# A change to a kernel

A Trainium2 kernel in raw Bass. Each change is traced through the code before it is run; then its result is given, and at the end why.

## The inputs

From the reference program:

~~~python
D_MODEL = 2048
BATCH = 1
SEQ = 256
DEPTH = 1
MIX_WIDTH = D_MODEL
DA_WIDTH = MIX_WIDTH // 2
RW_WIDTH = MIX_WIDTH - DA_WIDTH
DA_HEADS = 8
DA_V_DIM = DA_WIDTH // DA_HEADS
DA_QK_DIM = DA_V_DIM // 2
RW_HEAD_SIZE = 64
RW_HEADS = RW_WIDTH // RW_HEAD_SIZE
RW_DECAY_LORA = 64
RW_A_LORA = 64
RW_GATE_LORA = 160
IN_COLS = 3 * DA_WIDTH + 3 * RW_WIDTH
Q_BLOCK = 128
N_GROUPS = 4
EXPERTS_PER_GROUP = 8
N_EXPERTS = N_GROUPS * EXPERTS_PER_GROUP
TOP_K_IN_GROUP = 2
D_EXPERT = 512
MOE_BLOCK = 128
NORM_EPS = 1e-6
LN_X_EPS = 64e-5
kernel_name = 'hybrid_diffattn_rwkv7_hmoe'
_drawn_inputs = setup_inputs
def setup_inputs(seed: int = 0) -> dict:
    key = jax.random.key(seed)
    keys = iter(jax.random.split(key, 48))
    def nrm(shape, scale):
        return scale * jax.random.normal(next(keys), shape, jnp.float32)
    def uni(shape, lo, hi):
        return jax.random.uniform(next(keys), shape, jnp.float32, lo, hi)
    L, D = DEPTH, D_MODEL
    return {
        'x': nrm((BATCH, SEQ, D), 1.0),
        'g_mix': 1.0 + nrm((L, D), 0.02),
        'w_in': nrm((L, D, IN_COLS), D ** -0.5),
        'w_out': nrm((L, MIX_WIDTH, D), MIX_WIDTH ** -0.5),
        'da_lambda_q1': nrm((L, DA_QK_DIM), 0.1),
        'da_lambda_k1': nrm((L, DA_QK_DIM), 0.1),
        'da_lambda_q2': nrm((L, DA_QK_DIM), 0.1),
        'da_lambda_k2': nrm((L, DA_QK_DIM), 0.1),
        'da_subln_g': 1.0 + nrm((L, DA_V_DIM), 0.02),
        'rw_mu_x': uni((L, 3, D), 0.0, 1.0),
        'rw_mu_rkv': uni((L, 3, RW_WIDTH), 0.0, 1.0),
        'rw_w0': uni((L, RW_WIDTH), -2.5, 0.5),
        'rw_w1': nrm((L, D, RW_DECAY_LORA), D ** -0.5),
        'rw_w2': nrm((L, RW_DECAY_LORA, RW_WIDTH), 0.3 * RW_DECAY_LORA ** -0.5),
        'rw_a0': nrm((L, RW_WIDTH), 0.1),
        'rw_a1': nrm((L, D, RW_A_LORA), D ** -0.5),
        'rw_a2': nrm((L, RW_A_LORA, RW_WIDTH), 0.5 * RW_A_LORA ** -0.5),
        'rw_g1': nrm((L, D, RW_GATE_LORA), D ** -0.5),
        'rw_g2': nrm((L, RW_GATE_LORA, RW_WIDTH), RW_GATE_LORA ** -0.5),
        'rw_k_k': 0.85 + nrm((L, RW_WIDTH), 0.02),
        'rw_k_a': 1.0 + nrm((L, RW_WIDTH), 0.02),
        'rw_r_k': nrm((L, RW_HEADS, RW_HEAD_SIZE), 0.1),
        'rw_ln_w': 1.0 + nrm((L, RW_WIDTH), 0.02),
        'rw_ln_b': nrm((L, RW_WIDTH), 0.01),
        'g_ffn': 1.0 + nrm((L, D), 0.02),
        'moe_w_group': nrm((L, D, N_GROUPS), D ** -0.5),
        'moe_b_group': nrm((L, N_GROUPS), 0.01),
        'moe_w_expert': nrm((L, D, N_EXPERTS), D ** -0.5),
        'moe_b_expert': nrm((L, N_GROUPS, EXPERTS_PER_GROUP), 0.01),
        'moe_w_gate': nrm((L, N_EXPERTS, D, D_EXPERT), D ** -0.5),
        'moe_w_up': nrm((L, N_EXPERTS, D, D_EXPERT), D ** -0.5),
        'moe_w_down': nrm((L, N_EXPERTS, D_EXPERT, D), D_EXPERT ** -0.5),
        'g_final': 1.0 + nrm((D,), 0.02),
    }
def setup_inputs(seed=0):
    import zlib
    import numpy as np
    out = dict(_drawn_inputs(seed))
    spreads = {}
    factors = {'rw_k_k': 29.907,
     'rw_k_a': 3.26,
     'rw_ln_w': 4.867,
     'rw_ln_b': 17.551,
     'moe_b_group': 24.093,
     'moe_b_expert': 15.145,
     'g_final': 7.539,
     'da_lambda_k1': 4.476,
     'da_lambda_q2': 4.53,
     'da_subln_g': 8.0,
     'g_ffn': 3.457}
    for name, (base, spread) in spreads.items():
        noise = np.random.default_rng([zlib.crc32(name.encode()), seed]).standard_normal(out[name].shape)
        drawn = base * np.exp(spread * noise) if base else spread * noise
        out[name] = __import__('jax').numpy.asarray(drawn.astype(out[name].dtype))
    for name, factor in factors.items():
        out[name] = (out[name] * factor).astype(out[name].dtype)
    return out
~~~

## The kernel

This version passes the check below. Parts that the changes do not touch are left out, as marked.

~~~python
import math
from contextlib import ExitStack
import concourse.bass as bass
from concourse import mybir
ALU = mybir.AluOpType
ACT = mybir.ActivationFunctionType
AX = mybir.AxisListType
F32 = mybir.dt.float32
I32 = mybir.dt.int32
P = 128
S = 256
D = 2048
TT = S // P
L = 64
NC = S // L
KT = D // P
CW = 512
MW = D // 2
MT = MW // P
QC = 3 * MW // MT
KQ = KT // 4
NE, NG, EG = 32, 4, 8
# ... lines 23 to 44 left out
def one(p):
    return slice(p, p + 1) if isinstance(p, int) else bass.ds(p, 1)
def bcast(ap, n):
    return ap.unsqueeze(2).broadcast_to([ap.shape[0], ap.shape[1], n])
def hybrid_layer(nc, x, g_mix, w_in, w_out, da_lambda_q1, da_lambda_k1, da_lambda_q2, da_lambda_k2, da_subln_g,
# ... lines 50 to 52 left out
    with ExitStack() as ctx:
# ... lines 54 to 57 left out
        ps = ctx.enter_context(nc.psum_tensor("ps", [P, 8, CW], F32))
# ... lines 59 to 61 left out
        oT = sb("oT", [P, KT, S])[:, :, :]
# ... lines 63 to 66 left out
        same64 = sb("same64", [P, P])
# ... lines 68 to 123 left out
        before = otok.rearrange("p a b -> p (a b)")[:, MW:MW + 4 * S].rearrange("p (a b) -> p a b", a=4)
# ... lines 125 to 131 left out
        amats, ARs, Kts, Bts, rkrs, tokss, TuFs = ([None, None] for _ in range(7))
        q = 0
        for par in range(2):
            amats[par], q = work(q, NC, 4, L)
        ARin, q = work(q, NC, 2, L)
        for par in range(2):
# ... lines 138 to 141 left out
        vst, q = work(q, S)
        assert q <= 5376
        spare = otok.rearrange("p a b -> p (a b)")
        for par in range(2):
# ... lines 146 to 152 left out
        m16, m32, m64, eye = same16[:, 0:L], same32[:, 0:L], cross64[:, 0:L], same16[:, L:P]
# ... lines 154 to 163 left out
        for par in range(2):
# ... lines 165 to 174 left out
        for par in range(2):
# ... lines 176 to 209 left out
        s_prA = sem("rkv_block_copied")
# ... lines 211 to 223 left out
        r_vst = sem("pair_v_staged")
        r_arc = sem("pair_factors_copied")
        r_sc = sem("pair_products_done")
        r_am = sem("pair_products_masked")
        r_bo = sem("pair_bonus_summed")
        r_bn = sem("pair_bonus_ready")
# ... lines 230 to 233 left out
        r_upv = sem("pair_inverse_step_added")
# ... lines 235 to 239 left out
        r_tk = sem("pair_turned")
        r_tka = sem("pair_token_major_ready")
        r_s = sem("pair_solve_done")
        r_sv = sem("pair_solve_copied_first_head")
        r_sw = sem("pair_solve_copied_second_head")
        r_y = sem("pair_outputs_done")
        r_yv = sem("pair_outputs_copied_first_head")
        r_yw = sem("pair_outputs_copied_second_head")
        s_pa = sem("qkv_block_projected")
        s_paA = sem("qkv_block_copied")
# ... lines 250 to 331 left out
        more, q = work(q, NE)
# ... lines 333 to 409 left out
        w_out_t = w_out.rearrange("a (k p) n -> p (a k) n", p=P)
        RW0 = 3 * MW
        RB = 3 * MW // CW
# ... lines 413 to 418 stand in the diff
            at = 0
            for v, n in group:
                if len(v.shape) == 3:
                    v = v.rearrange("a b c -> a (b c)")
                eng.dma_start(dst[at:at + n, :], v.rearrange("a (k p) -> (a k) p", p=P)).then_inc(s_rows, 16)
                at += n
        block = ctx.enter_context(nc.Block())
        @block.sync
        def _(sp):
            def load_rkv(n, first=False):
                for kq in range(4):
                    if not first:
# ... lines 431 to 445 left out
            with sp.Fori(0, MT) as p:
                for kq in range(4):
                    sp.wait_ge(s_free, p * 4 + (4 * RB + kq - 3))
# ... lines 449 to 458 left out
            sp.wait_ge(r_yv, MT + 1)
            sp.wait_ge(r_yw, MT + 1)
# ... lines 461 to 526 left out
        def _(pool):
# ... lines 528 to 552 left out
            own.mark(g.tensor_tensor(again[:, 0:P].rearrange("p (a b) -> p a b", a=2), causal[:, :, hi],
                                     same64[:, hi].unsqueeze(1).broadcast_to([P, 2, L]), ALU.mult))
            own.mark(g.tensor_tensor(cross64[:, :], same64[:, :], same32[:, :], ALU.subtract))
# ... lines 556 to 566 left out
            own.mark(g.tensor_tensor(fold32[:, :], fold32[:, :], ident[:, 96:128], ALU.add))
            own.join()
# ... lines 569 to 575 stand in the diff
                if n:
                    pool.wait_ge(r_y, n)
                g.tensor_copy(ARs[par], ARin).then_inc(r_arc, 1)
            def cross_blocks(n, par):
                pool.wait_ge(r_am, n * 4 + 4)
                for dst, m in ((C1, m32), (C2, m64)):
                    g.tensor_tensor(dst, amats[par][:, :, 0, :], m.unsqueeze(1).broadcast_to([P, NC, L]),
                                    ALU.mult).then_inc(r_c, 1)
            def shift_bonus(n):
                pool.wait_ge(r_bn, n + 1)
                at = projR[:, 2 * MT + n, :]
                g.tensor_scalar(at, at, col(V_LNB + n), None, ALU.add).then_inc(s_bg, 1)
            copy_factors(0, 0)
            pool.wait_ge(s_vmix, 1)
            g.tensor_copy(vst, projR[:, 2 * MT, :]).then_inc(r_vst, 1)
# ... lines 591 to 618 left out
        def _(pe):
# ... lines 620 to 651 left out
            def rkv_block(n, fold=False, outs=False):
                for kq in range(4):
# ... lines 654 to 657 left out
                    for c in range(4):
                        if kq == 0:
                            pe.wait_ge(s_prA, n * 4 + c + 1)
# ... lines 661 to 700 left out
            for half in range(2):
                for i in range(MT):
                    m, j, bank = 4 * half + i // 2, i % 2, (4 + i) % 8 if half == 0 else i
                    if half == 1:
                        pe.wait_ge(s_l3, i + 5)
                    elif i >= 4:
                        pe.wait_ge(s_prA, 4 * 4 + i - 3)
# ... lines 708 to 710 left out
                for i in range(4):
                    m, bank = 4 * half + i, 4 * (1 - half) + i
                    pe.wait_ge(s_l3, 12 * half + (i + 1))
                    mm(ps[:, bank, 0:S], g2a[:, m * P:(m + 1) * P], tga[:, :], start=True, stop=False)
                for i in range(4):
                    m, bank = 4 * half + i, 4 * (1 - half) + i
                    mm(ps[:, bank, 0:S], g2b[0:32, m * P:(m + 1) * P], tgb[0:32, :], start=False, stop=True).then_inc(s_l2, 1)
            rkv_block(4, outs=True)
            heads = [slice(0, L), slice(L, P)]
            def products(q, par):
                pe.wait_ge(r_prep, q + 1)
                for j in range(2):
                    for cc in range(2):
                        c = 2 * j + cc
                        for n, f in enumerate((Bts[par], Kts[par])):
                            for h, rows in enumerate(heads):
                                last = mm(ps[rows, 2 * h + j, cc * S + n * P:cc * S + (n + 1) * P], f[rows, c * L:(c + 1) * L],
# ... lines 728 to 745 stand in the diff
                    if n > 1:
                        pe.wait_ge(r_upv, q * 5 + (n - 1))
# ... lines 748 to 750 left out
                        each(Um, lambda rows, c: Tm[rows, c, :], L).then_inc(r_sq, 1)
                elif n in (4, 6):
# ... lines 753 to 776 stand in the diff
                        last = mm(ps[rows, 4 + h, S + c * L:S + (c + 1) * L], Kts[par][rows, c * L:(c + 1) * L],
                                  eye[rows, :], start=True, stop=True)
                last.then_inc(r_tk, 1)
            def solve(p, par, k):
                c, phase = k // 3, k % 3
                amat, AR, TuF = amats[par], ARs[par], TuFs[par]
# ... lines 783 to 797 stand in the diff
                    if c:
                        for h, rows in enumerate(heads):
                            last = mm(ps[rows, 4 + h, 0:L], AR[rows, c, 0, :], H[rows, :], start=False, stop=True)
                    last.then_inc(r_s, 1)
                elif phase == 1:
                    for h, rows in enumerate(heads):
                        last = mm(ps[rows, 4 + h, L:2 * L], TuF[rows, c, :], Rs[rows, :], start=True, stop=True)
                    last.then_inc(r_s, 1)
                else:
                    if c < NC - 1:
                        for h, rows in enumerate(heads):
                            mm(ps[rows, 4 + h, 2 * L:3 * L], tb[rows, :], SA[rows, :], start=True, stop=False)
                        if c:
                            for h, rows in enumerate(heads):
                                mm(ps[rows, 4 + h, 2 * L:3 * L], eye[rows, :], H[rows, :], start=False, stop=False)
                        for h, rows in enumerate(heads):
                            last = mm(ps[rows, 4 + h, 2 * L:3 * L], tk[rows, :], tv[rows, :], start=False, stop=True)
                        last.then_inc(r_s, 1)
                    for h, rows in enumerate(heads):
                        mm(ps[rows, 2 * h + 1, c * L:(c + 1) * L], tv[rows, :], amat[rows, c, 3, :], start=True, stop=False)
                    if c:
                        for h, rows in enumerate(heads):
                            mm(ps[rows, 2 * h + 1, c * L:(c + 1) * L], H[rows, :], AR[rows, c, 1, :], start=False, stop=False)
                    for h, rows in enumerate(heads):
# ... lines 822 to 829 stand in the diff
                    if kq == 0 and half == 0:
                        pe.wait_ge(s_paA, p * 3 + c + 2)
                        if p == 0 and c == 1:
# ... lines 833 to 838 stand in the diff
                    for k in (2 * half, 2 * half + 1):
                        last = mm(ps[:, 6 + (par + c) % 2, 0:S], wv[:, k, c * P:(c + 1) * P], xT[:, kq * KQ + k, :],
                                  start=(kq == 0 and k == 0), stop=(kq == 3 and k == KQ - 1))
                    if half == 1:
                        if c == 2:
                            last.then_inc(s_free, 1)
                        elif kq == 3:
                            last.then_inc(s_pa, 1)
            pe.sem_inc(r_y, 1)
            for i in range(16):
                c, kq = i // 4, i % 4
                if i == 2:
# ... lines 851 to 862 stand in the diff
                if kq == 0:
                    if c < 2:
                        pe.wait_ge(s_nst, c + 3)
                    else:
                        pe.wait_ge(s_prA, 4 * RB + c - 1)
# ... lines 868 to 873 left out
                elif kq == 3:
                    last.then_inc(s_pr, 1)
            pe.wait_ge(s_prA, 4 * RB + 3)
            def group_mean(m, bank, at):
                mm(ps[:, bank, at:at + S], same64[:, :], oT[:, MT + m, :], start=True, stop=True).then_inc(s_mean, 1)
# ... lines 879 to 908 stand in the diff
                    if t == 0:
                        pe.wait_ge(s_ring[s], uses)
                    wv = eslot[s].rearrange("p (k n) -> p k n", k=4)
                    for k in range(4):
                        last = mm(ps[:, 4 + t, :], oT[:, half * MT + 4 * u + k, t * P:(t + 1) * P], wv[:, k, :],
# ... lines 914 to 936 left out
            def scores(h):
                if h > 1:
                    pe.wait_ge(t_mx, h - 1)
                for c, rows in enumerate(heads):
                    bank = 2 * (h % 2) + c
# ... lines 942 to 958 left out
            pe.wait_ge(r_yv, MT + 1)
            pe.wait_ge(r_yw, MT + 1)
            group_mean(MT - 1, 2, 0)
            pe.wait_ge(s_paA, 3 * MT + 3)
# ... lines 963 to 1139 left out
        def _(act):
# ... lines 1141 to 1143 left out
            act.sem_inc(s_prA, 4)
            act.sem_inc(s_paA, 3)
# ... lines 1146 to 1165 left out
            def rkv_copies(n):
                for c in range(4):
# ... lines 1168 to 1171 left out
                    a.copy(projR[:, one(n * 4 + c), :], ps[:, c, 0:S]).then_inc(s_prA, 1)
# ... lines 1173 to 1178 left out
            a.copy(tta[64:128, :], ps[64:128, 4, 0:S]).then_inc(s_la, 1)
# ... lines 1180 to 1183 left out
            a.copy(tgp, ps[:, 6, 0:S]).then_inc(s_la, 1)
# ... lines 1185 to 1187 left out
            for half in range(2):
                for i in range(MT):
                    m, j, bank = 4 * half + i // 2, i % 2, (4 + i) % 8 if half == 0 else i
# ... lines 1191 to 1193 left out
                for i in range(4):
                    act.wait_ge(s_l2, 12 * half + (MT + i + 1))
                    a.copy(gate[:, 4 * half + i, :], ps[:, 4 * (1 - half) + i, 0:S]).then_inc(s_l3, 1)
# ... lines 1197 to 1200 left out
            second = slice(L, P)
            both = (slice(0, L), second)
            def exps(n):
                act.wait_ge(r_g, n + 1)
                a.activation(E2[:, :], Gs[:, :], ACT.Exp, scale=-1.0)
                a.activation(Gp[:, :], Gp[:, :], ACT.Exp)
                a.activation(Gs[:, :], Gs[:, :], ACT.Exp).then_inc(r_e, 1)
            def state_scales(par):
                a.activation(hscs[par], hsa, ACT.Exp).then_inc(r_h, 1)
            def power(q, n):
                act.wait_ge(r_sq, q * 4 + n + 1)
                width = (L, 2 * L, 2 * L)[n]
                a.copy(Wm[second, :, :], ps[second, 2, 0:NC * width].rearrange("p (c t) -> p c t", c=NC)[:, :, 0:L]).then_inc(r_sqa, 1)
            def merge(q, j):
                act.wait_ge(r_m, q * 2 + j + 1)
# ... lines 1216 to 1228 stand in the diff
            def last_block_copy(c):
                if c < 3:
                    act.wait_ge(s_pr, (RB - 1) * 3 + c + 1)
                else:
                    act.wait_ge(s_free, 4 * RB)
                a.copy(projR[:, (RB - 1) * 4 + c, :], ps[:, 6 + c % 2, 0:S]).then_inc(s_prA, 1)
            act.sem_inc(r_yw, 1)
            exps(0)
            state_scales(0)
            act.wait_ge(r_prep, 1)
            exps(1)
            state_scales(1)
            rkv_copies(4)
            last_block_copy(0)
            power(0, 0)
            power(0, 1)
# ... lines 1245 to 1253 stand in the diff
                c, phase = k // 3, k % 3
                act.wait_ge(r_s, p * 11 + k + 1)
                at = ps[second, 5, phase * L:(phase + 1) * L]
                if phase < 2:
                    a.copy((Rs, SA)[phase][second, :], at).then_inc(r_sw, 1)
                else:
                    a.activation(Hs[(c + 1) % 2][second, :], at, ACT.Copy, scale=hscs[par][second, c:c + 1]).then_inc(r_sw, 1)
            def qkv_copy(p, par, c):
                if c < 2:
                    act.wait_ge(s_pa, p * 2 + c + 1)
                else:
                    act.wait_ge(s_free, p * 4 + (4 * RB + 4))
                a.copy(projA[:, one(p * 3 + c), :], ps[:, 6 + (par + c) % 2, 0:S]).then_inc(s_paA, 1)
            def group_squares(m):
                act.wait_ge(s_cen, m + 1)
                a.activation(projR[:, m, :], oT[:, MT + m, :], ACT.Square).then_inc(s_csq, 1)
            def group_std(m):
# ... lines 1271 to 1305 stand in the diff
            def head_exps(h):
                act.wait_ge(t_mx, h + 1)
                pw, ssm = pws[h % 2], ssms[h % 2]
                for t, cs in enumerate((slice(0, P), slice(P, 3 * P))):
# ... lines 1310 to 1315 left out
            group_std(MT - 2)
            head_v(0)
            group_squares(MT - 1)
            group_std(MT - 1)
            head_exps(0)
            head_v(1)
            for h in range(MT):
                act.wait_ge(t_at, h + 1)
                a.copy(aT.rearrange("p a b -> p (a b)"), ps[:, 6, 0:3 * P]).then_inc(t_ata, 1)
# ... lines 1325 to 1342 left out
            for n in range(2 * D // CW):
# ... lines 1344 to 1349 left out
                a.copy(xtr[:, n % 2, :, :].rearrange("p a b -> p (a b)"), ps[:, n % 4, :]).then_inc(m_xa, 1)
# ... lines 1351 to 1357 left out
            def tokens(n):
                act.wait_ge(m_g, n + 1)
                a.copy(xg, ps[:, 0, :]).then_inc(m_xg, 1)
# ... lines 1361 to 1364 left out
            def turned_picks(b, rows=slice(0, P)):
                act.wait_ge(m_gt, b + 1)
                a.copy(pickT[rows, :, :].rearrange("p a b -> p (a b)"), ps[rows, 4, 0:S]).then_inc(m_gtc, 1)
# ... lines 1368 to 1378 left out
            def outputs(n, u):
                act.wait_ge(m_read, n * CHUNKS + CHUNKS)
                a.copy(yo[u * B:(u + 1) * B, 0, :], ps[0:B, 3, :])
                a.copy(yo[u * B:(u + 1) * B, 1, :], ps[B:2 * B, 3, :]).then_inc(m_ya, 1)
# ... lines 1383 to 1421 left out
        def _(dve):
# ... lines 1423 to 1468 left out
            def mix_block(n):
                dve.wait_ge(s_prA, 4 * n + 8)
# ... lines 1471 to 1489 left out
            def key_norms(m):
                dve.wait_ge(s_nst, m // 2 + 1)
                own.mark(v.tensor_scalar(tmp[:, m, :], tmp[:, m, :], 1e-12, None, ALU.max))
                own.join()
                own.mark(v.reciprocal(tmp[:, m, :], tmp[:, m, :]))
# ... lines 1495 to 1498 left out
            def mix_last(m):
                dve.wait_ge(s_prA, 4 * RB + m + 1)
                src, was = projR[:, 4 * (RB - 1) + m, :], before[:, 3, :]
                own.join()
                own.mark(v.tensor_tensor(was[:, 1:S], src[:, 0:S - 1], src[:, 1:S], ALU.subtract))
                own.mark(v.tensor_scalar(was[:, 0:1], src[:, 0:1], -1.0, None, ALU.mult))
                own.join()
                own.mark(v.scalar_tensor_tensor(src, was, col(V_MU + 4 * (RB - 1) + m), src, ALU.mult, ALU.add))
            def decay_sums(n, first=False):
                lwf = lw.rearrange("p a b -> p (a b)")
                at = slice(n * S, n * S + S) if isinstance(n, int) else bass.ds(n * S, S)
# ... lines 1510 to 1521 left out
            def plain_factors(n, par):
                Kt, Bt = Kts[par], Bts[par]
                ap_, rp, kp, kkp = asig[:, one(n), :], projR[:, one(n), :], projR[:, one(n + MT), :], kk[:, one(n), :]
                own.mark(v.tensor_scalar(Kt, ap_, pcol(vec, V_KA, n), pcol(small, 16, n), ALU.mult, ALU.add))
                own.mark(v.tensor_tensor(Bt, kkp, ap_, ALU.mult))
                own.join()
                own.mark(v.tensor_tensor(Kt, Kt, kp, ALU.mult))
                own.join()
                own.mark(v.scalar_tensor_tensor(rkrs[par], rp, pcol(vec, V_RK, n), Kt, ALU.mult, ALU.mult))
            def decayed_factors(n, par, first=False):
                Kt, Bt = Kts[par], Bts[par]
                rp, kkp = projR[:, one(n), :], kk[:, one(n), :]
                dve.wait_ge(r_e, n + 1)
                if not first:
                    dve.wait_ge(r_arc, n)
                by = lambda q: q.rearrange("p a (c t) -> p (a c) t", c=NC)
                own.mark(v.tensor_tensor(ARin[:, :, 1, :], by(rp), chunks(Gs[:, :]), ALU.mult))
                own.mark(v.scalar_tensor_tensor(ARin[:, :, 0, :], by(kkp), -1.0, chunks(Gp[:, :]), ALU.mult, ALU.mult))
                own.mark(v.tensor_tensor(Bt, Bt, E2[:, :], ALU.mult))
                own.mark(v.tensor_tensor(Kt, Kt, E2[:, :], ALU.mult))
                own.join()
# ... lines 1543 to 1550 stand in the diff
                                    ps[rows, 2 * h + j, :].rearrange("p (c t) -> p c t", c=4),
                                    mask2[rows, :, :].rearrange("p a t -> p (a t)").unsqueeze(1).broadcast_to([L, 4, 2 * L]),
                                    ALU.mult).then_inc(r_am, 1)
            def triangles(q, par):
                dve.wait_ge(r_am, q * 4 + 4)
                own.mark(v.tensor_tensor(Um, amats[par][:, :, 0, :], four(m16), ALU.mult))
                own.join()
# ... lines 1558 to 1579 stand in the diff
                if n:
                    add_half(1, right).then_inc(r_upv, 1)
            def inverse_step(q, n):
                if n == 2:
                    dve.wait_ge(r_sq, q * 4 + 4)
                else:
                    dve.wait_ge(r_up, q * 2 + 1)
                own.mark(add_half(0, plain))
                own.mark(add_half(1, plain))
                own.join()
                dve.sem_inc(r_upv, 1)
                v.transpose(Tu, Tm).then_inc(r_tu, 1)
            def whole_inverse(q, par):
                dve.wait_ge(r_up, q * 2 + 2)
                dve.wait_ge(r_tu, q * 2 + 2)
                for h, rows in enumerate((first, second)):
                    last = v.tensor_tensor(TuFs[par][rows, :, :], Tu[rows, :, :], plain(ps[rows, 2 * h, :]), ALU.add)
                last.then_inc(r_upv, 1)
            dve.sem_inc(r_yv, 1)
            key_norms(0)
            unit_keys(0)
            decay_sums(0, first=True)
            plain_factors(0, 0)
            decayed_factors(0, 0, first=True)
            key_norms(1)
            unit_keys(1)
            decay_sums(1)
            plain_factors(1, 1)
            key_norms(2)
            unit_keys(2)
            mix_block(4)
            own.join()
# ... lines 1612 to 1618 stand in the diff
            inverse_step(0, 2)
            decayed_factors(1, 1)
            inverse_step(0, 3)
            whole_inverse(0, 0)
            def centre(m, bank, at):
                dve.wait_ge(s_mean, m + 1)
                y = oT[:, MT + m, :]
                v.scalar_tensor_tensor(y, ps[:, bank, at:at + S], -1.0 / L, y, ALU.mult, ALU.add).then_inc(s_cen, 1)
            def variance(m, bank, at):
                dve.wait_ge(s_var, m + 1)
                v.tensor_scalar(projR[:, MT + m, :], ps[:, bank, at:at + S], 1.0 / L, 64e-5, ALU.mult, ALU.add).then_inc(s_vo, 1)
            def group_factors(m):
                dve.wait_ge(s_gsd, m + 1)
                own.mark(v.reciprocal(projR[:, MT + m, :], projR[:, MT + m, :]))
            def group_output(m):
                y = oT[:, MT + m, :]
                own.join()
                own.mark(v.tensor_tensor(y, y, projR[:, MT + m, :], ALU.mult))
                dve.wait_ge(s_bg, m + 1)
                own.join()
                own.mark(v.scalar_tensor_tensor(y, y, col(V_LNW + m), projR[:, 2 * MT + m, :], ALU.mult, ALU.add))
                own.join()
                v.tensor_tensor(y, y, gate[:, m, :], ALU.mult).then_inc(s_rw, 1)
            def solve_copy(p, par, k):
                c, phase = k // 3, k % 3
                dve.wait_ge(r_s, p * 11 + k + 1)
                at = ps[first, 4, phase * L:(phase + 1) * L]
                if phase < 2:
                    v.tensor_copy((Rs, SA)[phase][first, :], at).then_inc(r_sv, 1)
                else:
# ... lines 1649 to 1699 stand in the diff
                if t == 0:
                    dve.wait_ge(s_uo, j + 1)
                else:
                    dve.wait_ge(s_free, WO + 2 * j + 2)
                at = res[:, t, j * CW:(j + 1) * CW]
                v.tensor_tensor(at, at, ps[:, 4 + t, :], ALU.add).then_inc(s_uov, 1)
# ... lines 1706 to 1732 left out
            def head_output(h):
                dve.wait_ge(t_o, h + 1)
                v.tensor_copy(otok.rearrange("p (t h) d -> p t h d", t=TT)[:, :, h:h + 1, :],
                              ps[:, 7, 0:S].rearrange("p (t d) -> p t d", t=TT).unsqueeze(2)).then_inc(t_ov, 1)
# ... lines 1737 to 1771 left out
            for n in range(2 * D // CW):
# ... lines 1773 to 1777 left out
                at = res[:, t, j * CW:(j + 1) * CW]
                v.tensor_tensor(at, at, ps[:, 4 + t, :], ALU.add).then_inc(s_uov, 1)
# ... lines 1780 to 1782 left out
                v.tensor_tensor(xh[:, t, j * CW:(j + 1) * CW], at, gvec[:, j * CW:(j + 1) * CW], ALU.mult).then_inc(m_xh, 1)
# ... lines 1784 to 1829 left out
            def gate_picks(e0):
                for u in range(G4):
                    for t in range(TT):
                        v.tensor_scalar(pickg[:, t, u * B:(u + 1) * B], iota4[:, 0:B], slot[:, t, one(e0 + u)],
                                        gk[:, t, one(e0 + u)], ALU.is_equal, ALU.mult).then_inc(m_sg, 1)
# ... lines 1835 to 1842 left out
            def add(b):
                for t in range(TT):
                    for c in range(G4):
                        dve.wait_ge(m_sc, b * 8 + (4 * t + c + 1))
                        at = res[:, t, c * CW:(c + 1) * CW]
                        v.tensor_tensor(at, at, ps[:, 4 + c, :], ALU.add).then_inc(m_add, 1)
# ... lines 1849 to 1923 left out
            for t in range(TT):
# ... lines 1925 to 1929 left out
                for half in range(2):
                    at = hg[:, t, half * D // 2:(half + 1) * D // 2]
                    v.tensor_scalar(at, at, rs2[:, t:t + 1], None, ALU.mult).then_inc(m_fo, 1)
# ... lines 1933 to 1955 left out
~~~

## The check

Each version is built for the chip and then run in the instruction-level simulator with its race detector on. The run must end, and the outputs must be finite and agree with the reference within bounds. A version can fail by a data race, a semaphore race, a deadlock, NaN or inf, wrong values, a read of memory that it has not written, or a refusal by the build. The simulator fills memory that was never written with NaN and refuses most reads of bytes that still belong to an earlier tile.

## Change 1, to the kernel above

~~~diff
--- before.py
+++ after.py
@@ -413,6 +413,8 @@
         WO = 4 * RB + 4 * MT
         ROW_LOADS = 11
         DIST_STEPS = 2 + MT + 3
+        SOLVES = ((0, 1), (2,), (3, 4), (5, 6), (7,), (8,), (9,), (10,), (11,))
+        DENSE = (4, 2, 2, 3, 2, 3, 2, 3, 3)
         HALVES = (4, 6, 7, 9, 10, 12, 13, 14)
         xn = oT.rearrange("p k s -> p (k s)").rearrange("p (t d) -> p t d", t=TT)
         def load_rows(eng, dst, group):
@@ -569,7 +571,7 @@
             g.tensor_tensor(same16[:, hi], ident[:, lo], ident[:, hi], ALU.add).then_inc(s_mask, 1)
             def stage_v(n):
                 pool.wait_ge(r_prep, n + 1)
-                pool.wait_ge(r_tk, n * 2 - 1)
+                pool.wait_ge(r_tk, n * 3 - 1)
                 g.tensor_copy(vst, projR[:, n + 2 * MT, :]).then_inc(r_vst, 1)
             def copy_factors(n, par):
                 pool.wait_ge(r_prep, n + 1)
@@ -728,18 +730,25 @@
                                           ARin[rows, c, :, :], start=True, stop=True)
                                 if cc == 1 and n == 1:
                                     last.then_inc(r_sc, 1)
-            def bonus(q, par):
+            def bonus(q, par, bank, at):
                 pe.wait_ge(r_am, q * 4 + 4)
-                mm(ps[:, 0, 0:S], same64[:, :], rkrs[par], start=True, stop=True).then_inc(r_bo, 1)
+                mm(ps[:, bank, at:at + S], same64[:, :], rkrs[par], start=True, stop=True).then_inc(r_bo, 1)
             def each(lhs, rhs, width):
                 for c in range(NC):
                     for h, rows in enumerate(heads):
                         last = mm(ps[rows, 2 * h, c * width:(c + 1) * width], lhs[rows, c, :], rhs(rows, c), start=True, stop=True)
                 return last
+            def turn_in_halves(q, f):
+                for c in range(NC):
+                    for h, rows in enumerate(heads):
+                        last = mm(ps[rows, 2 * h, S + c * L:S + (c + 1) * L], f[rows, c * L:(c + 1) * L], eye[rows, :],
+                                  start=True, stop=True)
+                last.then_inc(r_tk, 1)
             def inverse(q, n):
                 if n == 0:
                     pe.wait_ge(r_x, q + 1)
-                    pe.wait_ge(r_bn, q + 1)
+                    if q == 0:
+                        pe.wait_ge(r_bn, q + 1)
                     each(Um, lambda rows, c: Wm[rows, c, :], L).then_inc(r_sq, 1)
                 elif n < 4:
                     pe.wait_ge(r_xt, q * 3 + n)
@@ -753,24 +762,21 @@
                     j = n // 2 - 2
                     pe.wait_ge(r_c, q * 2 + j + 1)
                     pe.wait_ge(r_upv, q * 5 + j + 3)
+                    if j == 0:
+                        turn_in_halves(q, Bts[q % 2])
+                    else:
+                        pe.wait_ge(r_vst, q + 1)
+                        turn_in_halves(q, vst)
                     each((C1, C2)[j], lambda rows, c: Tm[rows, c, :], L).then_inc(r_m, 1)
                 else:
                     j = (n - 5) // 2
                     pe.wait_ge(r_ma, q * 2 + j + 1)
                     pe.wait_ge(r_tu, q * 2 + j + 1)
+                    pe.wait_ge(r_tka, q * 3 + j + 1)
                     if j == 0:
                         each(Tu, lambda rows, c: Mm[rows, c, :], L).then_inc(r_up, 1)
                     else:
                         each(Mm, lambda rows, c: Tu[rows, c, :], L).then_inc(r_up, 1)
-            def turn_vb(q, par):
-                pe.wait_ge(r_upv, q * 5 + 5)
-                pe.wait_ge(r_vst, q + 1)
-                for n, f in enumerate((vst, Bts[par])):
-                    for c in range(NC):
-                        for h, rows in enumerate(heads):
-                            last = mm(ps[rows, 2 * h, n * S + c * L:n * S + (c + 1) * L], f[rows, c * L:(c + 1) * L],
-                                      eye[rows, :], start=True, stop=True)
-                last.then_inc(r_tk, 1)
             def turn_k(q, par):
                 for c in range(NC):
                     for h, rows in enumerate(heads):
@@ -783,15 +789,14 @@
                 tv, tb, tk = (tokss[par][:, n, c, :] for n in range(3))
                 H = Hs[c % 2]
                 if k == 0:
-                    pe.wait_ge(r_tka, p * 2 + 2)
+                    pe.wait_ge(r_tka, p * 3 + 3)
+                    pe.wait_ge(r_upv, p * 5 + 5)
                     pe.wait_ge(r_arc, p + 1)
                     pe.wait_ge(r_yv, p + 1)
                     pe.wait_ge(r_yw, p + 1)
                 else:
                     pe.wait_ge(r_sv, p * 11 + k)
                     pe.wait_ge(r_sw, p * 11 + k)
-                if k == 1:
-                    pe.wait_ge(r_upv, p * 5 + 5)
                 if phase == 0:
                     for h, rows in enumerate(heads):
                         last = mm(ps[rows, 4 + h, 0:L], amat[rows, c, 2, :], tv[rows, :], start=True, stop=(c == 0))
@@ -822,8 +827,8 @@
                         last = mm(ps[rows, 2 * h + 1, c * L:(c + 1) * L], SA[rows, :], amat[rows, c, 1, :], start=False, stop=True)
                     if c == NC - 1:
                         last.then_inc(r_y, 1)
-            def project(p, par, step):
-                for i in (2 * step, 2 * step + 1):
+            def project(p, par, steps):
+                for i in steps:
                     c, kq, half = i // 8, i // 2 % 4, i % 2
                     if c == 0 and half == 0:
                         pe.wait_ge(s_ring[kq], p * 16 + (16 * RB + 16))
@@ -833,6 +838,8 @@
                             pe.wait_ge(s_prA, 4 * RB + 4)
                         if p > 1 and c == 0:
                             pe.wait_ge(s_vo, p - 1)
+                        if p < MT - 1 and c == 1:
+                            pe.wait_ge(r_bn, p + 2)
                         if p > 0 and c == 2:
                             pe.wait_ge(s_cen, p)
                     wv = eslot[kq][:, 0:KQ * QC].rearrange("p (k n) -> p k n", k=KQ)
@@ -851,12 +858,10 @@
                     pe.wait_ge(s_prA, 4 * RB)
                     products(0, 0)
                 elif i == 4:
-                    bonus(0, 0)
+                    bonus(0, 0, 0, 0)
                 elif 6 <= i < 14:
                     inverse(0, i - 6)
                 elif i == 14:
-                    turn_vb(0, 0)
-                elif i == 15:
                     turn_k(0, 0)
                 if c == 0:
                     pe.wait_ge(s_ring[kq], (RB - 1) * 16 + 16)
@@ -879,30 +884,45 @@
             def group_variance(m, bank, at):
                 pe.wait_ge(s_csq, m + 1)
                 mm(ps[:, bank, at:at + S], same64[:, :], projR[:, m, :], start=True, stop=True).then_inc(s_var, 1)
-            def pair(p, par, more=True):
+            def pair(p, par):
                 q, qar = p + 1, 1 - par
+                at = 0
+                for k in range(9):
+                    solve(p, par, SOLVES[k][0])
+                    if k == 0:
+                        products(q, qar)
+                    else:
+                        inverse(q, k - 1)
+                    if len(SOLVES[k]) == 2:
+                        solve(p, par, SOLVES[k][1])
+                    if k == 8:
+                        turn_k(q, qar)
+                    if k == 1:
+                        pe.wait_ge(s_paA, p * 3 + 3)
+                        if p == 0:
+                            pe.wait_ge(s_prA, 4 * RB + 4)
+                        bonus(q, qar, 7 - par, S)
+                    project(p, par, range(at, at + DENSE[k]))
+                    at += DENSE[k]
+                    if p and k == 4:
+                        pe.wait_ge(s_paA, p * 3 + 4)
+                        group_mean(p - 1, 6 + par, S)
+                    if p and k == 7:
+                        pe.wait_ge(s_paA, p * 3 + 5)
+                        group_variance(p - 1, 7 - par, S)
+            def last_pair(p, par):
                 for k in range(12):
                     solve(p, par, k)
-                    if more:
-                        if k == 0:
-                            products(q, qar)
-                        elif k == 1:
-                            bonus(q, qar)
-                        elif k < 10:
-                            inverse(q, k - 2)
-                        elif k == 10:
-                            turn_vb(q, qar)
-                        else:
-                            turn_k(q, qar)
-                    project(p, par, k)
-                    if p and k == 5:
+                    project(p, par, (2 * k, 2 * k + 1))
+                    if k == 5:
                         pe.wait_ge(s_paA, p * 3 + 4)
                         group_mean(p - 1, 6 + par, S)
-                    if p and k == 9:
+                    if k == 9:
                         pe.wait_ge(s_paA, p * 3 + 5)
                         group_variance(p - 1, 7 - par, S)
-            for p in range(MT):
-                pair(p, p % 2, more=(p < MT - 1))
+            for p in range(MT - 1):
+                pair(p, p % 2)
+            last_pair(MT - 1, (MT - 1) % 2)
             def out_tile(jbase, jj, t, half, uses, parts=(0, 1)):
                 for u in parts:
                     s = 2 * jj + u
@@ -1216,13 +1236,13 @@
                 for h, rows in enumerate(both):
                     last = a.copy(Mm[rows, :, :], chunks(ps[rows, 2 * h, 0:S]))
                 last.then_inc(r_ma, 1)
-            def token_vb(q, par):
-                act.wait_ge(r_tk, q * 2 + 1)
+            def token_half(q, par, n):
+                act.wait_ge(r_tk, q * 3 + 2 - n)
                 for h, rows in enumerate(both):
-                    last = a.copy(tokss[par][rows, 0:2, :, :].rearrange("p a c i -> p (a c i)"), ps[rows, 2 * h, :])
+                    last = a.copy(tokss[par][rows, n, :, :].rearrange("p c i -> p (c i)"), ps[rows, 2 * h, S:2 * S])
                 last.then_inc(r_tka, 1)
             def token_k(q, par):
-                act.wait_ge(r_tk, q * 2 + 2)
+                act.wait_ge(r_tk, q * 3 + 3)
                 for h, rows in enumerate(both):
                     last = a.copy(tokss[par][rows, 2, :, :].rearrange("p c i -> p (c i)"), ps[rows, 4 + h, S:2 * S])
                 last.then_inc(r_tka, 1)
@@ -1245,9 +1265,10 @@
             last_block_copy(1)
             power(0, 2)
             merge(0, 0)
+            token_half(0, 0, 1)
             last_block_copy(2)
             merge(0, 1)
-            token_vb(0, 0)
+            token_half(0, 0, 0)
             token_k(0, 0)
             last_block_copy(3)
             def solve_copy(p, par, k):
@@ -1271,35 +1292,47 @@
                 act.wait_ge(s_vo, m + 1)
                 at = projR[:, MT + m, :]
                 a.activation(at, at, ACT.Sqrt).then_inc(s_gsd, 1)
-            def pair(p, par, more=True, prep=True):
+            def pair(p, par, prep=True):
                 q, qar = p + 1, 1 - par
-                for k in range(12):
-                    if k < 11:
-                        solve_copy(p, par, k)
-                    if more and 2 <= k < 5:
-                        power(q, k - 2)
+                for k in range(8):
+                    solve_copy(p, par, SOLVES[k][0])
+                    if 1 <= k < 4:
+                        power(q, k - 1)
+                    if len(SOLVES[k]) == 2:
+                        solve_copy(p, par, SOLVES[k][1])
+                    if p > 1 and k == 0:
+                        group_std(p - 2)
+                    if k in (3, 6):
+                        qkv_copy(p, par, k // 3 - 1)
+                    if k in (5, 7):
+                        merge(q, k // 2 - 2)
+                        token_half(q, qar, (7 - k) // 2)
+                    if prep and k == 5:
+                        exps(p + 2)
+                    if p and k == 6:
+                        group_squares(p - 1)
+                    if prep and k == 7:
+                        act.wait_ge(r_sv, p * 11 + 9)
+                        state_scales(par)
+                act.wait_ge(r_y, p + 2)
+                a.copy(oT[second, one(p + MT), :], ps[second, 3, 0:S]).then_inc(r_yw, 1)
+                token_k(q, qar)
+                qkv_copy(p, par, 2)
+            def last_pair(p, par):
+                for k in range(11):
+                    solve_copy(p, par, k)
                     if k in (4, 8):
                         qkv_copy(p, par, k // 4 - 1)
-                    if p > 1 and k == 1:
+                    if k == 1:
                         group_std(p - 2)
-                    if p and k == 7:
+                    if k == 7:
                         group_squares(p - 1)
-                    if prep and k == 5:
-                        exps(p + 2)
-                    if more and k in (6, 8):
-                        merge(q, k // 2 - 3)
-                    if more and k == 10:
-                        token_vb(q, qar)
-                    if prep and k == 10:
-                        act.wait_ge(r_sv, p * 11 + 9)
-                        state_scales(par)
-                if more:
-                    token_k(q, qar)
                 act.wait_ge(r_y, p + 2)
                 a.copy(oT[second, one(p + MT), :], ps[second, 3, 0:S]).then_inc(r_yw, 1)
                 qkv_copy(p, par, 2)
-            for p in range(MT):
-                pair(p, p % 2, more=(p < MT - 1), prep=(p < MT - 2))
+            for p in range(MT - 1):
+                pair(p, p % 2, prep=(p < MT - 2))
+            last_pair(MT - 1, (MT - 1) % 2)
             def head_v(h):
                 act.wait_ge(t_vt, h + 1)
                 a.copy(vtoks[h % 2].rearrange("p a b -> p (a b)"), ps[:, 6, 0:S]).then_inc(t_vta, 1)
@@ -1543,8 +1576,9 @@
                 dve.sem_inc(r_prep, 1)
             first, second = slice(0, L), slice(L, P)
             four = lambda q: q.unsqueeze(1).broadcast_to([P, NC, L])
-            def mask_products(q, par):
-                for n, (j, h) in enumerate(((0, 0), (0, 1), (1, 0), (1, 1))):
+            def mask_products(q, par, ns=range(4)):
+                for n in ns:
+                    j, h = n // 2, n % 2
                     rows = (first, second)[h]
                     dve.wait_ge(r_sc, q * 4 + n + 1)
                     v.tensor_tensor(amats[par][rows, 2 * j:2 * j + 2, :, :].rearrange("p c (n a) t -> p (c n) (a t)", n=2),
@@ -1558,22 +1592,24 @@
                 own.mark(v.transpose(Wm, Um))
                 own.join()
                 v.tensor_tensor(Tm, Wm, four(eye), ALU.add).then_inc(r_x, 1)
-            def bonus(q, par):
+            def bonus(q, bank, at):
                 dve.wait_ge(r_bo, q + 1)
                 dve.wait_ge(r_vst, q + 1)
                 vp = projR[:, one(q + 2 * MT), :]
-                v.tensor_tensor(vp, vp, ps[:, 0, 0:S].unsqueeze(1), ALU.mult).then_inc(r_bn, 1)
+                v.tensor_tensor(vp, vp, ps[:, bank, at:at + S].unsqueeze(1), ALU.mult).then_inc(r_bn, 1)
             def add_half(h, at):
                 rows = (first, second)[h]
                 return v.tensor_tensor(Tm[rows, :, :], Tm[rows, :, :], at(ps[rows, 2 * h, :]), ALU.add)
             right = lambda q: q.rearrange("p (c a t) -> p c a t", c=NC, a=2)[:, :, 1, :]
             left = lambda q: q.rearrange("p (c a t) -> p c a t", c=NC, a=2)[:, :, 0, :]
             plain = lambda q: chunks(q[:, 0:S])
-            def power(q, n):
+            def power(q, n, between=None):
                 dve.wait_ge(r_sq, q * 4 + n + 1)
                 own.mark(v.tensor_copy(Wm[first, :, :], (left if n else plain)(ps[first, 0, :])))
                 if n:
                     own.mark(add_half(0, right))
+                if between:
+                    solve_copy(*between)
                 dve.wait_ge(r_sqa, q * 3 + n + 1)
                 own.join()
                 v.transpose(Um, Wm).then_inc(r_xt, 1)
@@ -1612,7 +1648,7 @@
             dve.sem_inc(s_vmix, 1)
             mask_products(0, 0)
             triangles(0, 0)
-            bonus(0, 0)
+            bonus(0, 0, 0)
             power(0, 0)
             power(0, 1)
             power(0, 2)
@@ -1649,51 +1685,68 @@
                     if c == 0:
                         dve.wait_ge(r_h, p + 1)
                     v.tensor_scalar(Hs[(c + 1) % 2][first, :], at, hscs[par][first, c:c + 1], None, ALU.mult).then_inc(r_sv, 1)
-            def pair(p, par, more=True, prep=True):
+            def pair(p, par, prep=True):
                 q, qar = p + 1, 1 - par
-                for k in range(12):
-                    if k < 11:
-                        solve_copy(p, par, k)
-                    if more:
-                        if k == 0:
-                            mask_products(q, qar)
-                        elif k == 1:
-                            triangles(q, qar)
-                            bonus(q, qar)
-                        elif k < 5:
-                            power(q, k - 2)
-                        elif k in (5, 7):
-                            inverse_step(q, k // 2)
-                        elif k == 9:
-                            whole_inverse(q, qar)
-                    if prep:
-                        if k == 4:
-                            decay_sums(p + 2)
-                        elif k == 6:
-                            plain_factors(p + 2, par)
-                        elif k == 8:
-                            decayed_factors(p + 2, par)
-                    if p and k == 6:
-                        centre(p - 1, 6 + par, S)
-                    if p and k == 10:
-                        variance(p - 1, 7 - par, S)
-                    if k == 9:
-                        if p > 1:
-                            group_factors(p - 2)
-                        else:
-                            mix_last(2 * p)
-                    if k == 10 and p + 3 < MT:
-                        key_norms(p + 3)
+                solve_copy(p, par, 0)
+                mask_products(q, qar, (0, 1))
+                solve_copy(p, par, 1)
+                mask_products(q, qar, (2, 3))
+                triangles(q, qar)
+                solve_copy(p, par, 2)
+                power(q, 0)
+                bonus(q, 7 - par, S)
+                solve_copy(p, par, 3)
+                power(q, 1, between=(p, par, 4))
+                solve_copy(p, par, 5)
+                power(q, 2, between=(p, par, 6))
+                if p > 2:
+                    group_output(p - 3)
+                elif p:
+                    mix_last(2 * p - 1)
+                solve_copy(p, par, 7)
+                inverse_step(q, 2)
+                if prep:
+                    decay_sums(p + 2)
+                solve_copy(p, par, 8)
+                if p:
+                    centre(p - 1, 6 + par, S)
+                if prep:
+                    plain_factors(p + 2, par)
+                solve_copy(p, par, 9)
+                inverse_step(q, 3)
+                if prep:
+                    decayed_factors(p + 2, par)
+                solve_copy(p, par, 10)
+                if p > 1:
+                    group_factors(p - 2)
+                else:
+                    mix_last(2 * p)
+                if p + 3 < MT:
+                    key_norms(p + 3)
+                whole_inverse(q, qar)
                 dve.wait_ge(r_y, p + 2)
                 v.tensor_copy(oT[first, one(p + MT), :], ps[first, 1, 0:S].unsqueeze(1)).then_inc(r_yv, 1)
+                if p:
+                    variance(p - 1, 7 - par, S)
                 if p + 3 < MT:
                     unit_keys(p + 3)
-                if p > 1:
-                    group_output(p - 2)
-                else:
-                    mix_last(2 * p + 1)
-            for p in range(MT):
-                pair(p, p % 2, more=(p < MT - 1), prep=(p < MT - 2))
+            def last_pair(p, par):
+                for k in range(11):
+                    solve_copy(p, par, k)
+                    if k == 3:
+                        group_output(p - 3)
+                    if k == 6:
+                        centre(p - 1, 6 + par, S)
+                    if k == 9:
+                        group_factors(p - 2)
+                    if k == 10:
+                        variance(p - 1, 7 - par, S)
+                dve.wait_ge(r_y, p + 2)
+                v.tensor_copy(oT[first, one(p + MT), :], ps[first, 1, 0:S].unsqueeze(1)).then_inc(r_yv, 1)
+                group_output(p - 2)
+            for p in range(MT - 1):
+                pair(p, p % 2, prep=(p < MT - 2))
+            last_pair(MT - 1, (MT - 1) % 2)
             dve.wait_ge(s_dist, DIST_STEPS)
             def add_rwkv_tile(n):
                 t, j = n % 2, n // 2
~~~

### Trace

1. The diff, hunk by hunk.
 - Constants: `SOLVES`, `DENSE`.
 - Pool `stage_v`: the wait on `r_tk` becomes n*3-1.
 - PE: `bonus` takes a bank and an offset. `turn_in_halves` (banks 0 and 2, columns 256 to 511, `r_tk`) replaces `turn_vb`. `inverse` gains waits on `r_vst` and `r_tka`. The `r_bn` wait is kept only for q == 0.
 - PE `solve`: k == 0 waits for `r_tka` p*3+3 and `r_upv` p*5+5.
 - PE `project`: takes a range of steps and waits for `r_bn` p+2 at c == 1.
 - PE prologue: `turn_vb` goes.
 - PE `pair`: nine slots, with up to two solves each. `last_pair` keeps twelve.
 - ACT: `token_half`, a new `pair`, `last_pair`.
 - DVE: `mask_products` takes `ns`, `bonus` takes a bank, `power` takes a `between` copy, and `pair` is reordered.

2. Counts. DENSE sums to 4+2+2+3+2+3+2+3+3 = 24, the number of steps i in `project` (three c, four kq, two halves). SOLVES lists 0 to 11 once each. Running totals of `at` are 4, 6, 8, 11, 13, 16, 18, 21, 24. Block c=0 ends in slot 2, c=1 in slot 5, c=2 in slot 8. These agree.

3. `r_tk` and `r_tka`: is each count reached by the right increment? Pair q gives Bts turned (3q+1), vst turned (3q+2), K turned (3q+3). `token_half(q, ., 1)` waits for 3q+1 and `token_half(q, ., 0)` for 3q+2; `token_k` waits for 3q+3. Pool's `stage_v(n)` waits for 3n-1 = 3(n-1)+2, the turn of the previous vst. Each wait names its producer, so this closes.

4. Banks 0 and 2 in `inverse`: for n = 4 the turn writes columns 256 to 511, and the wait `r_upv` q*5+3 stands before it. `r_upv` gives two increments from `power` n = 1, 2 and a third from `inverse_step(q, 2)`, so the earlier right-half reads are complete. ACT's copies of banks 0 and 2 are covered before n = 5 by `pe.wait_ge(r_tka, q * 3 + j + 1)`. This closes too.

5. Could `project` hang at i = 8 on `r_bn` p+2? It lies in slot 3. The PE's `bonus(q, ...)` is in slot 1, and the DVE's `bonus` follows `power(q, 0)`, which needs `inverse(q, 0)` from slot 1. No cycle. At i = 16 (slot 6) `s_cen` p needs `centre(p-1)`, after DVE copy 8. Solve 8 is in slot 5, and the mean is in slot 4. No cycle here either.

6. Banks 1 and 3. `products(q)` writes `ps[rows, 2 * h + j, ...]`: j=0 gives banks 0 and 2, j=1 gives banks 1 (rows 0-63) and 3 (rows 64-127). `solve` phase 2 writes `ps[rows, 2 * h + 1, c * L:(c + 1) * L]`, also banks 1 and 3. What keeps solve 2's output (c = 0, columns 0 to 63) from landing before the masks have read the products?

7. Old order on PE: solve 0, products, project, solve 1, `bonus(q, qar)`, project, solve 2. `bonus` begins with `pe.wait_ge(r_am, q * 4 + 4)`, so all four masks were done before solve 2. New order on PE: solve 0, products, solve 1, project i = 0..3, then slot 1: solve 2, `inverse(q, 0)`, `bonus`. Both `r_x` (in `inverse`) and `r_am` (in `bonus`) are now waited for after solve 2.

8. Waits that remain ahead of solve 2's output writes, for p = 0, q = 1: `pe.wait_ge(r_sv, 2)` and `pe.wait_ge(r_sw, 2)`. `r_sv` 2 comes from the DVE's `solve_copy(0, 0, 1)`. The DVE order is `solve_copy` 0, `mask_products(q, qar, (0, 1))`, `solve_copy` 1, `mask_products(q, qar, (2, 3))`. Ns 2 and 3 give j = 1, h = 0 and 1: exactly banks 1 and 3. The increment the PE needs is therefore issued before those two reads.

9. Does another edge close it? `r_sw` 2 comes from ACT, which has copied solves 0 and 1 only and has waited for no mask. `project` i = 0..3 waits for `s_ring` and for `s_paA` p*3+2, plus `s_vo` p-1 when p > 1. These come from DMA loads, from an earlier count of ACT, and from the previous pair's variance; none follows this pair's masks. Phase 2 of `solve` has no wait of its own before its matmuls, and its operands (`SA`, `tv`, `amat` of pair p) do not depend on `amats` of pair q.

10. In time: after `r_sv` 2 the DVE reads all 512 columns of bank 1, then of bank 3, for 64 rows each. The PE meanwhile has what is left of `project` i = 0..3 and then four short matmuls into banks 4 and 5 before it starts on banks 1 and 3, `start=True`. Same partitions, same bank, overlapping columns 0 to 63. The Trainium skill's PSUM page says that the hardware neither arbitrates nor stalls when TensorE writes a bank and quadrant another engine is reading; it raises a collision error and the reader mostly gets wrong data. The same happens for middle p = 3 (`r_sv` 35 against masks of q = 4) and for p = 6, the last trip of `pair`; `last_pair` has no products.

11. Remaining places, briefly. The bonus in bank 7-par, columns 256 to 511: its reader finishes before `project` c = 1 (same bank) through `r_bn`, and the `s_paA` p*3+3 wait precedes its write. `turn_k` in banks 4 and 5 comes after solve 11, beyond columns 0 to 191. Nothing earlier than step 8 fails.

12. Weighing: no hang, space problem or illegal operand appears. The first pair already has a PE write to banks 1 and 3 unordered with the DVE's masks 2 and 3, on every schedule in the sense that no semaphore orders them. Wrong values would be a consequence, but the race detector should report the access first. The forecast is a data race in PSUM.

Verdict before the run: it fails with a data race (chance of passing: 4 in 100).

### Result

The version failed with a data race.

~~~text
PsumBankConflict: PSUM bank conflict (core 0): PE WRITE(ps) and the earlier DVE READ(ps) both use PSUM bank 1, partitions 0-31, and nothing orders them: the earlier instruction is DVE instruction #188 and engine PE is only synchronized with DVE instructions through #187.
Prior Instruction I-6081 : DVE TensorTensor wait:S[pair_products_done]>=7 out=[dt.float32@wk_set+1536:[[5376, 64], [1, 512]]] in=[dt.float32@ps_set+512:[[4096, 64], [1, 512]], dt.float32@mask2_set:[[128, 64], [0, 4], [1, 128]]] op=AluOpType.mult  update:S[pair_products_masked]++1
Current Instruction I-1330 :  PE Matmult out=[dt.float32@ps_set+512:[[4096, 64], [1, 64]]] in=[dt.float32@wk_set+192:[[5376, 64], [1, 64]], dt.float32@ring_set+26624:[[32768, 64], [1, 64]]] start_tensor_calc=True stop_tensor_calc=False tile_size=(64, 64) tile_position=(0, 0) 
~~~

## Trying a fix

Steps 6 to 10 found this fault. The matmul into `ps_set+512` with 64 columns is solve 2's bank 1 write. DVE #188 is mask 2 of q = 1 (`pair_products_done` >= 7), while the PE knows only #187, `solve_copy(0, 0, 1)`. Mask 3 and bank 3 are equally exposed.

~~~diff
--- before.py
+++ after.py
@@ -889,4 +889,6 @@
                 at = 0
                 for k in range(9):
+                    if k == 1:
+                        pe.wait_ge(r_am, q * 4 + 4)
                     solve(p, par, SOLVES[k][0])
                     if k == 0:
~~~

Four masks per pair make `r_am` reach q * 4 + 4 only after banks 1 and 3 are read, so solve 2 and the later phase 2 writes follow them. The masks need only products and solve 1 from slot 0, so the wait closes no cycle. `last_pair` has no products. The remaining risk is a second race hidden by the first, perhaps in left-out lines; the printed turns, bonus banks and counts recount cleanly. Chance of passing: 87 in 100.

The patched version passed the check.

The run confirms that the wait at `k == 1` orders the masks before solve 2's output; the patched version was not run on a chip. This cures the fault and keeps the nine slots. It gives up one overlap: the four matmuls into banks 4 and 5 at the head of solve 2 now wait for all four masks too. The printed code shows no other place to mend, since `last_pair` has no products.

## Why change 1 failed

Two engines that use one PSUM bank and quadrant have to be ordered. The rule stands in the message and on the Trainium skill's PSUM page, by which overlap raises an error and mostly corrupts the reader, so a chip could return wrong values whenever the two overlap; that was not run. Before the change, `bonus(q, qar)` stood ahead of solve 2, and its `pe.wait_ge(r_am, q * 4 + 4)` protected banks 1 and 3 as well.

The trace in hindsight. The forecast was right. Steps 7 and 8 decided it, and both hold. The recounts hold as well: DENSE sums to 24, p = 3 waits for `r_sv` 35, and in solve 2 four matmuls precede the write to bank 1. The pass of the patched version shows that the checker accepts the rest of the change, including the half turns of step 4, the waits of step 5 and the bonus bank of step 11. The data loss described in step 10 was not run on a chip.

To carry over. When a block that contains a wait is moved later on an engine's queue, list every buffer or PSUM bank that the wait also protected for the instructions it used to precede, and check that each still has an ordering edge. A semaphore given before the reads on the other engine does not supply one.
